# A change to a kernel

A Trainium2 kernel in raw Bass. Each change is traced through the code before it is run; then its result is given, and at the end why.

## The inputs

From the reference program:

~~~python
D_MODEL = 1024
BATCH = 1
SEQ = 512
DEPTH = 4
N_MIXERS = 3
EPS = 1e-6
N_GLA = (DEPTH + 2) // 3
N_SGU = (DEPTH + 1) // 3
N_FOX = DEPTH // 3
GLA_HEADS = 4
GLA_DK = D_MODEL // (2 * GLA_HEADS)
GLA_DV = D_MODEL // GLA_HEADS
GLA_KD = GLA_HEADS * GLA_DK
GLA_VD = GLA_HEADS * GLA_DV
GLA_RANK = 16
GLA_NORMALIZER = 16.0
GLA_CHUNK = 64
GLA_IN = 2 * GLA_KD + 2 * GLA_VD + GLA_RANK
SGU_WIDTH = D_MODEL
SGU_GROUPS = 4
SGU_GDIM = SGU_WIDTH // SGU_GROUPS
SGU_CHUNK = 128
SGU_IN = 3 * SGU_WIDTH
FOX_HEADS = 16
FOX_DH = 64
FOX_AD = FOX_HEADS * FOX_DH
FOX_BLOCK = 128
FOX_IN = 4 * FOX_AD + FOX_HEADS
FORGET_BIAS_INIT = 2.0
DEPTH_2 = 2
N_MIXERS_2 = 2
NEG_INF = -1e30
MIX_WIDTH = D_MODEL
TOK_WIDTH = 3 * MIX_WIDTH // 4
MEM_WIDTH = MIX_WIDTH // 4
DILATED_GROUPS = ((128, 1), (512, 4), (2048, 16))
ATT_HEAD_DIM = 64
ATT_HEADS = TOK_WIDTH // ATT_HEAD_DIM
HEADS_PER_GROUP = ATT_HEADS // len(DILATED_GROUPS)
BAND_BLOCK = 64
REL_BUCKETS = 32
REL_MAX_DIST = 1024
def setup_inputs(seed=0):
    out = dict(first_inputs(seed))
    for name, value in second_inputs(seed + 1).items():
        if name != "x":
            out[name + "_2"] = value
    return out
def setup_inputs(seed=0):
    import zlib
    import numpy as np
    out = dict(_drawn_inputs(seed))
    spreads = {}
    factors = {'fox_b_f': 75.176, 'dn_out_norm_2': 19.72, 'fox_g_q': 3.718, 'fox_g_k': 3.915}
    for name, (base, spread) in spreads.items():
        noise = np.random.default_rng([zlib.crc32(name.encode()), seed]).standard_normal(out[name].shape)
        drawn = base * np.exp(spread * noise) if base else spread * noise
        out[name] = jnp.asarray(drawn.astype(out[name].dtype))
    for name, factor in factors.items():
        out[name] = (out[name] * factor).astype(out[name].dtype)
    return out
~~~

## The kernel

This version passes the check below. Parts that the changes do not touch are left out, as marked.

~~~python
import itertools
from contextlib import ExitStack
import concourse.bass as bass
from concourse import mybir
F32 = mybir.dt.float32
F32R = mybir.dt.float32r
I8 = mybir.dt.int8
BF16 = mybir.dt.bfloat16
ALU = mybir.AluOpType
ACT = mybir.ActivationFunctionType
AX = mybir.AxisListType.X
P = 128
S = 512
TT = S // P
# ... lines 15 to 22 left out
GH, GDK, GDV = 4, 128, 256
# ... lines 24 to 26 left out
FH, FD = 16, 64
AH, AHG = 12, 4
DILS = (1, 4, 16)
HALF = 64
NBUCKET, MAXDIST = 32, 1024
MH, MD, ML = 4, 64, 256
NH = 6
# ... lines 34 to 41 left out
def program(nc, io, out):
    ctx = ExitStack()
    with ctx:
# ... lines 45 to 50 left out
        PS = ctx.enter_context(nc.psum_tensor("PS", [P, 8, 512], F32))
# ... lines 52 to 63 left out
        ident = sb("ident", [P, P])
        ones = sb("ones", [P, P])
        vrows = sb("vrows", [P, P])
        vcols = sb("vcols", [P, P])
        eps = sb("eps", [P, 1])
# ... lines 69 to 87 left out
        def then_dve(ins):
            own["dve"] += 1
            ins.then_inc(dve_own, 1)
            nc.vector.wait_ge(dve_own, own["dve"])
# ... lines 92 to 347 left out
        start = region("start", xn=([P, TT, D],), mod=([P, 4, 4 * BW],), pad=([P, 2, BW],), tabs=([NBUCKET + 1, 3, 512],),
                       rows=([AHG, 3, 512],), table=([NBUCKET + 1, AH],))
# ... lines 350 to 456 left out
        def pre_act_cols(q, scale, nt, place):
            for k in range(KT):
# ... lines 459 to 462 left out
                nc.scalar.activation(hf[:, k % 2, 0:nt * P], place(k), ACT.Identity, scale=scale[:, k:k + 1],
                                     bias=0.0).then_inc(q.pre.hf, 1)
# ... lines 465 to 589 left out
        def trans_act(cur, nxt, L):
            a = nc.scalar
            n0 = TT * L
            def squares(t):
# ... lines 594 to 600 left out
                a.activation(stat[:, 28 + t:29 + t], stat[:, 16 + t:17 + t], ACT.Sqrt, bias=eps[:]).then_inc(trans.sd, 1)
            def xsquares(t):
# ... lines 603 to 609 left out
                a.activation(stat[:, 8 + t:9 + t], stat[:, t:t + 1], ACT.Sqrt, bias=eps[:]).then_inc(trans.sdx, 1)
            def spread(t):
# ... lines 612 to 616 left out
                for k in range(KT):
                    ins = a.activation(tmp[:, k * P:(k + 1) * P], PS[:, 2 * t + k // 4, (k % 4) * P:(k % 4 + 1) * P],
                                       ACT.Identity, scale=nxt.scale[:, k:k + 1],
                                       bias=nxt.bias[:, k:k + 1] if nxt.bias is not None else 0.0)
# ... lines 621 to 655 left out
        def trans_dve(cur, nxt, L):
            v = nc.vector
            n0 = TT * L
            def post(t):
# ... lines 660 to 670 left out
                v.tensor_tensor(x[:, t, :], x[:, t, :], y, ALU.add).then_inc(x_done, 1)
# ... lines 672 to 712 left out
        def gla_layer(i, j):
# ... lines 714 to 762 left out
            def pe():
                pe_ = nc.tensor
                def part(b, forms, c):
# ... lines 766 to 864 left out
            def act():
# ... lines 866 to 871 left out
                a.activation(r.qT[:], PS[:, 4:8, :], ACT.Copy, scale=float(GDK) ** -0.5).then_inc(ps_evac, 1)
# ... lines 873 to 880 left out
                a.activation(z_, z_, ACT.Ln, bias=1.0).then_inc(q.lab, 1)
# ... lines 882 to 894 left out
                def squares(g):
                    a.wait_ge(q.o, g + 1)
                    for t in range(TT):
                        then_act(a.activation(ajunk[:, 0:GDV], PS[:, 5 + t // 2, (t % 2) * GDV:(t % 2 + 1) * GDV], ACT.Square,
                                              scale=float(GDV) ** -0.5, accum_out=stat[:, 40 + t:41 + t]))
                    a.activation(stat[:, 44:48], stat[:, 40:44], ACT.Sqrt, bias=eps[:]).then_inc(q.rstd, 1)
                for h, g in heads:
                    for l in range(NE):
                        c = NE * g + l
                        a.wait_ge(q.e, c + 1)
                        a.activation(r.E[:, c % 2, :], r.E[:, c % 2, :], ACT.Exp, scale=1 / 16).then_inc(q.ex, 1)
# ... lines 906 to 918 left out
                        if l == 2:
# ... lines 920 to 923 left out
                            a.activation(r.dec[:], b_(h).rearrange("p (t s) -> p t s", t=TT)[:, :, P - 1], ACT.Exp,
                                         scale=1 / 16).then_inc(q.dec, 1)
                            a.activation(r.QX[:], b_(h), ACT.Exp, scale=1 / 16).then_inc(q.dec, 1)
# ... lines 927 to 935 left out
            def pool():
                p = nc.gpsimd
                pool_mod(i + 1, 28)
                for h, g in heads:
                    p.wait_ge(q.b_done, g + 1)
                    bt = b_(h).rearrange("p (t s) -> p t s", t=TT)
                    for l in range(NE):
# ... lines 943 to 951 left out
                        if l == 0:
                            p.tensor_tensor(e.rearrange("p (t s) -> p t s", t=TT),
                                            bt[:, :, P - 1:P].to_broadcast([P, TT, P]), bt, ALU.subtract).then_inc(q.e, 1)
# ... lines 955 to 966 left out
            def dve():
# ... lines 968 to 1009 left out
                for h, g in heads:
                    def copy_level(l):
                        c = NE * g + l
                        v.wait_ge(*((q.pe_e, c + 1) if l else (q.dg, g + 1)))
                        mask = ident[:].bitcast(mybir.dt.int32) if l == 0 else lvl[:, l - 1, :]
# ... lines 1015 to 1070 left out
        def sgu_layer(i, j):
# ... lines 1072 to 1100 left out
            def pe():
# ... lines 1102 to 1107 left out
                def part(b, c0, c1):
# ... lines 1109 to 1129 left out
                t_.matmul(PS[:, 5, :], ones[:], r.wsT[:].rearrange("p g t -> p (g t)"), start=True, stop=True).then_inc(q.wsT, 1)
                part(Z0, 2, 4)
                t_.wait_ge(q.vn, TT)
# ... lines 1133 to 1136 left out
                t_.wait_ge(q.gated, 4)
# ... lines 1138 to 1140 left out
                t_.wait_ge(q.gated, KT)
            def act():
                a = nc.scalar
                for n, b in enumerate(wb):
# ... lines 1145 to 1156 left out
                    if b is V1:
                        a.wait_ge(q.st_done, 1)
                        a.activation(r.rs[:], r.mv[:, :, 1], ACT.Sqrt).then_inc(q.lsd, 1)
            def pool():
                def mask():
# ... lines 1162 to 1165 left out
            def dve():
                v = nc.vector
                def mixed(k):
# ... lines 1169 to 1173 left out
                    v.tensor_tensor(r.usT[:, k, :], r.usT[:, k, :], h, ALU.mult).then_inc(q.gated, 1)
# ... lines 1175 to 1185 left out
                v.tensor_scalar(r.mv[:, :, 1], r.mv[:, :, 1], EPS, None, ALU.add).then_inc(q.st_done, 1)
# ... lines 1187 to 1191 left out
                for t in range(TT):
                    vt = r.v[:, t, :]
                    v.tensor_scalar(vt, vt, r.mv[:, t, 0:1], r.mv[:, t, 1:2], ALU.subtract, ALU.mult).then_inc(q.vn, 1)
# ... lines 1195 to 1210 left out
                v.wait_ge(q.gated, 4)
# ... lines 1212 to 1221 left out
                v.wait_ge(q.gated, KT)
# ... lines 1223 to 1236 left out
        def norm_heads(base, n_tiles, per, bank, banks, sums, sq, tile, gain, rows_at, spread):
            nr = per * n_tiles
            W = P // per
            rr, rhi, rlo = (z[0:nr] for z in rows_at)
            def pe():
                t_ = nc.tensor
                for n in range(n_tiles):
                    t_.wait_ge(lens.sq, base.sq + n + 1)
                    t_.matmul(PS[0:nr, bank, :], sums[:, nr - per * n:2 * nr - per * n], sq(n), start=n == 0,
                              stop=n == n_tiles - 1).then_inc(lens.sum, 1)
                t_.wait_ge(lens.rows, base.rows + 1)
# ... lines 1248 to 1252 left out
            def act(src):
                for n in range(n_tiles):
                    if n >= 2:
                        nc.scalar.wait_ge(lens.sum, base.sum + n - 1)
                    nc.scalar.activation(sq(n), src(n), ACT.Square, scale=float(W) ** -0.5 if per == 2 else 1.0).then_inc(lens.sq, 1)
                nc.scalar.wait_ge(lens.sum, base.sum + n_tiles)
                nc.scalar.activation(rr, PS[0:nr, bank, :], ACT.Sqrt, bias=eps[0:nr]).then_inc(lens.root, 1)
            def dve():
                v = nc.vector
                v.wait_ge(lens.root, base.root + 1)
                then_dve(v.reciprocal(rr, rr))
                then_dve(v.tensor_copy(rhi, rr))
                v.tensor_tensor(rlo, rr, rhi.bitcast(F32), ALU.subtract).then_inc(lens.rows, 1)
# ... lines 1266 to 1270 left out
        def fox_layer(i, j):
# ... lines 1272 to 1278 left out
            r = region(f"fox{j}", qT=([P, KT, S],), kT=([P, KT, S],), v=([P, TT, D],), szT=([P, KT, S],),
                       FR=([P, 4, S],), cm=([P, P],),
                       mask=([P, P], BF16), unit=([P, P], BF16), sums=([P, 4 * FH],), gains=([P, 8],),
# ... lines 1282 to 1304 left out
            def load():
# ... lines 1306 to 1321 left out
                for h in range(FH):
                    if h >= 4:
                        sp.wait_ge(q.ttr, 2 * TT * (h // 2 - 1))
                    sp.dma_start(r.FR[:, h % 4, :], bass.AP(decay_rows.tensor, h * S, [[0, P], [1, S]])).then_inc(FR_in[h % 4], 16)
                for n in range(ob.first + NS, ob.last + 1):
                    sp_chunk(n)
            def pe():
# ... lines 1329 to 1339 left out
                def scores(u):
                    for u2 in (u, u + 1):
                        h, t = units[u2]
                        rows = slice(FD * (h % 2), FD * (h % 2) + FD)
# ... lines 1344 to 1349 left out
                    for u2 in (u, u + 1):
                        t_.matmul(PS[:, u2 % 3, t * P:n], r.unit[:], r.mask[:], start=False, stop=True).then_inc(q.sc, 1)
# ... lines 1352 to 1359 left out
                def values(u):
# ... lines 1361 to 1365 left out
                    for k in range(t + 1):
                        for u2 in (u, u + 1):
                            h = units[u2][0]
                            rows = slice(FD * (h % 2), FD * (h % 2) + FD)
# ... lines 1370 to 1383 left out
            def act():
# ... lines 1385 to 1402 left out
                a.activation(z, z, ACT.Ln, bias=1.0).then_inc(q.lz, 1)
# ... lines 1404 to 1410 left out
                for u, (h, t) in enumerate(units):
                    a.wait_ge(q.ttr, u + 1)
                    p = pb(u)[:, 0:(t + 1) * P]
                    a.activation(p, p, ACT.Exp, scale=-1.0, bias=r.st[:, u % 3, 0:1], accum_out=r.st[:, u % 3, 1:2]).then_inc(q.ex, 1)
# ... lines 1415 to 1429 left out
            def dve():
# ... lines 1431 to 1445 left out
                v.tensor_tensor_scan(r.F, r.FR[0:FH, 1, :], r.F, 0.0, ALU.mult, ALU.add).then_inc(q.F_done, 1)
# ... lines 1447 to 1449 left out
                v.tensor_copy(r.mask[:], r.cm[:]).then_inc(q.cmb, 1)
                nh.dve()
                def scale(u):
# ... lines 1453 to 1464 left out
                for u, (h, t) in enumerate(units):
# ... lines 1466 to 1471 left out
                    v.tensor_tensor_reduce(out=pb(u)[:, 0:n], in0=PS[:, u % 3, 0:n], in1=r.FR[:, h % 4, 0:n], scale=-1.0,
                                           scalar=-NEG, op0=ALU.add, op1=ALU.min, accum_out=r.st[:, u % 3, 0:1]).then_inc(q.ttr, 1)
# ... lines 1474 to 1495 left out
        def softmax_units(units, u0, s0, p0, buf):
# ... lines 1497 to 1538 left out
            def act(out_view, between=None):
# ... lines 1540 to 1549 left out
                for u, w in enumerate(units):
                    a.wait_ge(su.ttr, w.u + 1)
                    p = Pb[:, w.u % 3, 0:w.n]
                    a.activation(p, p, ACT.Exp, scale=-1.0, bias=w.nm, accum_out=w.den).then_inc(su.ex, 1)
# ... lines 1554 to 1563 left out
            def dve(between=None):
                v = nc.vector
                def scale(w):
# ... lines 1567 to 1572 left out
                for u, w in enumerate(units):
# ... lines 1574 to 1576 left out
                    v.tensor_tensor_reduce(out=Pb[:, w.u % 3, 0:w.n], in0=PS[:, w.u % 3, 0:w.n], in1=w.bias, scale=-1.0,
                                           scalar=-NEG, op0=ALU.add, op1=ALU.min, accum_out=w.nm).then_inc(su.ttr, 1)
# ... lines 1579 to 1584 left out
        def memory_units(r):
            units = []
            for pair in range(MH // 2):
                for t, e in itertools.product(range(TT), range(2)):
                    h = 2 * pair + e
                    rows = slice(MD * e, MD * e + MD)
# ... lines 1591 to 1598 left out
        def att_layer(l):
# ... lines 1600 to 1636 left out
            for pair in range(AH // 2):
                for t, e in itertools.product(range(TT), range(2)):
                    h = 2 * pair + e
                    g, hh = h // AHG, h % AHG
                    rows = slice(64 * e, 64 * e + 64)
                    if g == 0:
                        lo, hi = max(t - 1, 0), min(t + 2, TT)
                        k = r.qk[rows, 6 + h // 2, lo * P:hi * P]
                        bias = r.B0[:, hh, (lo - t + 1) * P:(hi - t + 1) * P]
                        tiles = range(lo, hi)
                    else:
                        k = ORDER[g](r.qk[rows, 6 + h // 2, :], t)
                        bias = (r.B1, r.B2)[g - 1][:, hh, :]
# ... lines 1650 to 1682 left out
            def pe():
                t_ = nc.tensor
                def part(b, forms, c0, c1):
# ... lines 1686 to 1729 left out
                def natural_order():
                    for t in range(TT):
                        mm = t_.matmul(PS[:, 7, 64 * t:64 * t + 64], hf[:, 1, t * P:(t + 1) * P], r.nd[:, :, AHG:AH, :], start=True, stop=True)
                    mm.then_inc(q.rt, 1)
# ... lines 1734 to 1761 left out
            def act():
                a = nc.scalar
                a.wait_ge(band_out, 16 * AH)
                for h in range(AH):
                    g, hh = h // AHG, h % AHG
                    dst = (r.B0, r.B1, r.B2)[g][:, hh, :]
                    off = 127 if g == 0 else 255
                    n = 3 * P if g == 0 else P
                    a.dma_start(dst, bass.AP(scr[h].tensor, off, [[511, P], [1, n]])).then_inc(q.toe, 16)
# ... lines 1771 to 1775 left out
                a.activation(dst, src, ACT.Copy, scale=0.125).then_inc(ps_evac, 1)
# ... lines 1777 to 1801 left out
                def between(u):
# ... lines 1803 to 1806 left out
                    if u == NU + 2:
                        a.wait_ge(q.e1, 1)
                        a.activation(r.Ex, r.Ex, ACT.Exp, scale=-1.0).then_inc(q.e2, 1)
# ... lines 1810 to 1817 left out
            def dve():
# ... lines 1819 to 1828 left out
                def lowest():
                    v.wait_ge(q.rt, 1)
# ... lines 1831 to 1933 left out
        def dn_layer(l):
            q = sig("dn", "conv gdve gact gcol mask gr prep eg D Dx nt at "
                    "vte qg ti head root ve rm free")
            q.nrm = lens.nrm
            UN = FH * TT + AH * TT + 2 * MH * TT
            B = Group(xm=UN, pc=UN, xe=UN, te=UN, tm=UN, ym=UN, ve=0, sd=FH * TT + 2 * MH * TT,
                                rm=0, vm=0, sm=AH // 2, rr=AH // 2, os=KT * (DEPTH + 1), kte=0)
            q.xm, q.pc, q.xe, q.te, q.tm, q.ym = su.sc, su.ttr, su.ex, su.pts, su.pt, su.pv
# ... lines 1942 to 1946 left out
            HP = NH
            NL = len(LEVELS)
            r, f_, m_, d_ = overlays(
                "dn", dict(qkvT=([P, 3 * HP, S],), szT=([P, HP, S],), oT=([P, 2, S],), low=([P, TT, 24],),
                           par=([P, 2, 12],), z=([P, TT, 12],), g=([P, TT, 12],), beta=([P, TT, 12],), nbeta=([P, TT, 12],),
                           G=([P, 2, TT, NH],), nE=([P, 2, TT, NH],), L=([P, TT, 12],), eL=([P, TT, 12],),
                           kd=([P, TT, 12],), eps=([P, 1],), tri=([P, 2, P],), cm=([P, 2, P],), zr=([P, P], F32R), sums=([P, 4 * NH],)),
                dict(xn=([P, 2, D],), raw=([P, 2, D],)),
# ... lines 1955 to 1961 stand in the diff
            q.xn = region("dnx", xn=([P, TT, D],)).xn
            mem_raw, mem_n = f_.raw[:], f_.xn[:]
            tile = lambda n: r.qkvT[:, HP * (n % 2) + n // 2, :]
            nh = norm_heads(Group(sq=L0, sum=2 * L0, root=1, rows=1, nrm=L0), 2 * NH, 1, 2, (0, 1), r.sums,
                            lambda n: d_.AT[:, 0, n % 2, :], tile, lambda n: 1.0 if n % 2 else float(P) ** -0.5,
                            (d_.TT[:, 0, 0, :], hT_hi[:, 5, :], hT_lo[:, 5, :]),
                            lambda n: identr[0:2 * NH, n:n + 1].to_broadcast([2 * NH, P]))
# ... lines 1969 to 1977 left out
            q.modulated, q.scale, q.bias = None, vcol("mix_pre", KT), None
# ... lines 1979 to 1987 left out
            def cs(c):
                return slice(c * P, (c + 1) * P)
# ... lines 1990 to 1998 left out
            def invert_pe(h, lv, hop):
# ... lines 2000 to 2002 left out
                if hop < 2:
                    t_.wait_ge(q.pc, joined(h, lv - 1, g))
                    if lv == 1 and g == 0:
                        t_.wait_ge(q.te, B.te + h + 1)
                    for c in (2 * g, 2 * g + 1):
                        mm = t_.matmul(PS[:, g, P * (c % 2):P * (c % 2) + P], NT[:, cs(c)], mixed(Tm, lv, c), start=True, stop=True)
                    if lv < NL - 1:
                        for c in (2 * g, 2 * g + 1):
                            mm = t_.matmul(PS[:, g, 256 + P * (c % 2):256 + P * (c % 2) + P], M[:, cs(c)], mixed(TTh, lv, c),
                                           start=True, stop=True)
                    mm.then_inc(q.xm, 1)
                else:
                    t_.wait_ge(q.xe, B.xe + nth(h, lv, g))
# ... lines 2016 to 2020 left out
                        mm = t_.matmul(PS[:, 2 + g, 256 + P * (c % 2):256 + P * (c % 2) + P], XZ[:, g, P * (c % 2):P * (c % 2) + P],
                                       mixed(TTh, lv, c), start=True, stop=True)
                    mm.then_inc(q.ym, 1)
            def decay_pe(n, d):
                t_ = nc.tensor
# ... lines 2026 to 2032 stand in the diff
                mm.then_inc(q.gr, 1)
            def products_pe(n, m):
                t_ = nc.tensor
                if m == 0:
                    t_.wait_ge(q.eg, 2 * n + 2)
                for c in range(TT):
                    mm = t_.matmul(PS[:, (7, 4)[m], cs(c)], r.qkvT[:, HP + n, cs(c)], r.qkvT[:, (HP + n, n)[m], cs(c)], start=True, stop=True)
                mm.then_inc(q.prep, 1)
            def rows_pe(n, m):
                t_ = nc.tensor
                if m:
                    t_.wait_ge(q.vte, n + 1)
# ... lines 2045 to 2050 stand in the diff
                for c in range(TT):
                    mm = t_.transpose(PS[:, 7, cs(c)], NTs[n % 2][:, cs(c)], ident[:])
                mm.then_inc(q.tm, 1)
            def recur_pe(h, c, hop):
                t_ = nc.tensor
                for d in range(2):
                    cc = cs(c if d == 0 else TT - 1 - c)
                    i = (TT * h + c) * 2 + d
                    j = ((TT - 1) * h + c - 1) * 2 + d
# ... lines 2060 to 2066 stand in the diff
                        if c:
                            t_.wait_ge(q.sd, B.sd + j + 1)
                            t_.matmul(PS[:, 4 + d, 0:P], r.qkvT[:, HP + h, cc], d_.S[:, d, :], start=True, stop=True).then_inc(q.rm, 1)
                            qg = r.qkvT[:, h, cc] if d == 0 else d_.qg[:, h % 2, cc]
                            t_.matmul(PS[:, 6, cc], d_.S[:, d, :], qg, start=False, stop=False)
                    elif hop == 1:
                        if c:
                            t_.wait_ge(q.rr, B.rr + j + 1)
                        elif d == 0:
                            t_.wait_ge(q.pc, joined(h, NL - 1, 1))
                            t_.wait_ge(q.at, 2 * h + 2)
                            t_.wait_ge(q.kte, B.kte + h + 1)
                        rhs = d_.r[:, d, :] if c else d_.v[:, h % 2, cc]
                        t_.matmul(PS[:, 4 + d, P:2 * P], d_.TT[:, h % 2, 1 - d, cc], rhs, start=True, stop=True).then_inc(q.vm, 1)
                    else:
                        t_.wait_ge(q.ve, B.ve + i + 1)
                        if c < TT - 1:
                            kd = r.qkvT[:, 2 * HP + h, cc] if d == 0 else d_.ks[:, h % 2, cc]
                            t_.matmul(PS[:, 4 + d, 2 * P:3 * P], kd, d_.vn[:, d, :], start=True, stop=True).then_inc(q.sm, 1)
                        mm = t_.matmul(PS[:, 6, cc], d_.vn[:, d, :], d_.AT[:, h % 2, d, cc], start=False, stop=c == TT - 1 and d == 1)
                        if c == TT - 1 and d == 1:
                            mm.then_inc(q.head, 1)
            def pe():
# ... lines 2090 to 2106 left out
                t_.wait_ge(q.mask, 4)
                for d in range(2):
                    t_.matmul(PS[:, 7, 24 * d:24 * d + 24], r.tri[:, d, :], r.g[:, :, NH * d:NH * d + NH], start=True, stop=True)
                t_.matmul(PS[:, 7, 48:96], ones[:], r.g[:], start=True, stop=True).then_inc(q.gcol, 1)
                mem.pe([(q.mask, 4)])
# ... lines 2112 to 2114 left out
                decay_pe(0, 0)
                decay_pe(0, 1)
                t_.wait_ge(q.nrm, L0 + 2 * NH)
# ... lines 2118 to 2122 left out
                for h in range(NH + 1):
                    n = h + 1
                    for lv in range(1, NL):
                        for hop in range(4):
                            if h < NH:
# ... lines 2128 to 2133 stand in the diff
                                if lv == 5 and hop == 1:
                                    products_pe(n, 1)
                                    rows_pe(n, 0)
# ... lines 2137 to 2151 stand in the diff
            def act():
                a = nc.scalar
                for n, b in zip(kinds, wb):
                    act_feed(ahead(b))
                    a.wait_ge(w_used, b.last + 1)
# ... lines 2157 to 2165 left out
                    elif n == 5:
                        dst, src = evac_pair(b, 0, 4, r.szT[:, 2:6, :])
                        a.activation(dst, src, ACT.Silu).then_inc(ps_evac, 1)
                    else:
                        a.activation(m_.qm[:], PS[:, s:s + 2, :], ACT.Copy, scale=0.125).then_inc(ps_evac, 1)
# ... lines 2171 to 2176 left out
                a.activation(r.g[:], r.g[:], ACT.Ln, bias=1.0).then_inc(q.gact, 1)
# ... lines 2178 to 2191 left out
                def decay_act(n, d):
# ... lines 2193 to 2196 left out
                    a.activation(d_.eb[:] if d else ajunk[:], PS[:, 7, :], ACT.Exp).then_inc(q.eg, 1)
                    a.activation(decay(n, d), decay(n, d), ACT.Exp).then_inc(q.Dx, 1)
                def values_act(n):
                    a.wait_ge(q.prep, 4 * n + 3)
                    a.activation(d_.v[:, n % 2, :], PS[:, 5, :], ACT.Copy).then_inc(q.vte, 1)
                def upright_act(n):
                    a.wait_ge(q.tm, B.tm + n + 1)
                    a.wait_ge(q.at, 2 * n + 1)
                    a.activation(Ms[n % 2], PS[:, 7, :], ACT.Copy).then_inc(q.te, 1)
                def keys_act(n):
                    a.wait_ge(q.prep, 4 * n + 4)
                    for d in range(2):
                        kd = (r.qkvT[:, 2 * HP + n, :], d_.ks[:, n % 2, :])[d]
                        for c in range(TT):
                            ins = a.activation(kd[:, cs(c)], PS[:, 5, cs(c)], ACT.Identity,
                                               scale=r.kd[:, c, NH * d + n:NH * d + n + 1])
                    ins.then_inc(q.kte, 1)
                def recur_act(k, step):
                    for d in range(2):
                        c = step if d == 0 else TT - 1 - step
                        a.wait_ge(q.vm, B.vm + (TT * k + step) * 2 + d + 1)
                        a.activation(d_.vn[:, d, :], PS[:, 4 + d, P:2 * P], ACT.Identity,
                                     scale=r.beta[:, c, NH * d + k:NH * d + k + 1]).then_inc(q.ve, 1)
# ... lines 2220 to 2224 left out
                for h in range(NH + 1):
                    n = h + 1
                    for lv in range(1, NL):
                        if h < NH:
                            for g in range(2):
                                m = 512 if lv < NL - 1 else 256
                                a.wait_ge(q.xm, B.xm + nth(h, lv, g))
# ... lines 2232 to 2234 left out
                        if n < NH:
                            if lv == 2 or lv == 3:
                                decay_act(n, lv - 2)
                            if lv == 5:
                                values_act(n)
# ... lines 2240 to 2253 stand in the diff
                p.wait_ge(*q.region_free)
                p.dma_start(r.par[:, 0, :], bass.AP(io["dn_a_log_2"].tensor, 0, [[0, P], [1, 12]])).then_inc(mem_x.landed, 16)
                p.dma_start(r.par[:, 1, :], bass.AP(io["dn_dt_bias_2"].tensor, 0, [[0, P], [1, 12]])).then_inc(mem_x.landed, 16)
                p.dma_start(mem_raw, io["mem_2"].rearrange("a (t p) d -> p (a t) d", p=P)).then_inc(mem_x.landed, 16)
                p.memset(r.eps[:], EPS)
                p.memset(m_.zero[:], 0.0)
                p.memset(m_.mst[:], 0.0).then_inc(q.mask, 1)
# ... lines 2261 to 2263 left out
                ins.then_inc(q.mask, 1)
                for d, sgn in ((0, 1), (1, -1)):
# ... lines 2266 to 2269 left out
                    p.affine_select(out=r.cm[:, d, :], in_=r.cm[:, d, :], compare_op=ALU.is_ge, fill=NEG, base=0,
                                    pattern=[[sgn, P]], channel_multiplier=-sgn).then_inc(q.mask, 1)
                p.wait_ge(su.po, 10)
                for n in range(NH):
                    if n >= 2:
                        p.wait_ge(q.xm, B.xm + nth(n - 2, NL - 1, 1))
                    for d in range(2):
                        ins = p.tensor_copy(Tms[n % 2][:, d, :].rearrange("p (c s) -> p c s", c=TT),
# ... lines 2278 to 2284 stand in the diff
                        ins = p.tensor_copy(d_.TT[:, n % 2, d, :].rearrange("p (c s) -> p c s", c=TT),
                                            ident[:].unsqueeze(1).to_broadcast([P, TT, P]))
                    ins.then_inc(q.ti, 1)
                    p.wait_ge(q.eg, 2 * n + 2)
                    p.wait_ge(q.nrm, L0 + 2 * n + 1)
                    p.tensor_tensor(d_.qg[:, n % 2, :], d_.eb[:], r.qkvT[:, n, :], ALU.mult).then_inc(q.qg, 1)
# ... lines 2291 to 2293 left out
            def dve():
# ... lines 2295 to 2297 left out
                for n, b in zip(kinds, wb):
# ... lines 2299 to 2303 left out
                    for tap in (2, 0, 1, 3, 4):
                        o = tap - CONV // 2
                        lo, hi = max(0, -o), S - max(0, o)
# ... lines 2307 to 2325 left out
                for d in range(2):
                    v.tensor_tensor(r.z[:, :, NH * d:NH * d + NH], r.low[:, :, 12 * d:12 * d + NH],
                                    r.par[:, 1:2, NH * d:NH * d + NH].to_broadcast([P, TT, NH]), ALU.add).then_inc(q.gdve, 1)
# ... lines 2329 to 2332 left out
                then_dve(v.scalar_tensor_tensor(out=r.g[:], in0=r.z[:], scalar=0.0, in1=r.g[:], op0=ALU.max, op1=ALU.add))
                v.tensor_scalar(r.nbeta[:], r.beta[:], -1.0, None, ALU.mult)
                v.scalar_tensor_tensor(out=r.g[:], in0=r.g[:], scalar=-1.0, in1=r.par[:, 0:1, :].to_broadcast([P, TT, 12]),
# ... lines 2336 to 2342 left out
                for d in range(2):
                    ins = v.tensor_tensor(r.kd[:, :, NH * d:NH * d + NH], r.L[:, :, NH * d:NH * d + NH], r.G[:, d, :, :], ALU.subtract)
# ... lines 2345 to 2350 left out
                v.wait_ge(q.nrm, L0 + 2 * NH)
                def decay_dve(n, d):
                    v.wait_ge(q.gr, 2 * n + d + 1)
                    for c in range(TT):
                        ins = v.scalar_tensor_tensor(out=decay(n, d)[:, cs(c)], in0=PS[:, 7, cs(c)],
# ... lines 2356 to 2391 stand in the diff
                    for g in range(2):
                        v.wait_ge(q.ym, B.ym + nth(h, lv, g))
                        new = [PS[:, 2 + g, m:m + 256].rearrange("p (c b h s) -> p c b h s", c=2, h=2, s=s) for m in (0, 256)]
                        if lv < NL - 1:
                            v.copy_predicated(mixed(Tms[h % 2], lv, 2 * g, 2), mask, new[0])
                        v.copy_predicated(mixed(d_.TT[:, h % 2], lv, 2 * g, 2), mask, new[1]).then_inc(q.pc, 1)
                def residual_dve(k, step):
                    for d in range(2):
                        c = step if d == 0 else TT - 1 - step
                        v.wait_ge(q.rm, B.rm + ((TT - 1) * k + step - 1) * 2 + d + 1)
                        v.scalar_tensor_tensor(out=d_.r[:, d, :], in0=PS[:, 4 + d, 0:P], scalar=r.nE[:, d, c, k:k + 1],
                                               in1=d_.v[:, k % 2, cs(c)], op0=ALU.mult, op1=ALU.add).then_inc(q.rr, 1)
                def state_dve(k, step):
                    for d in range(2):
                        c = step if d == 0 else TT - 1 - step
                        j = ((TT - 1) * k + step) * 2 + d
                        v.wait_ge(q.sm, B.sm + j + 1)
                        new = PS[:, 4 + d, 2 * P:3 * P]
                        if step == 0:
                            v.tensor_copy(d_.S[:, d, :], new).then_inc(q.sd, 1)
                        else:
                            v.wait_ge(q.sd, B.sd + j - 1)
                            v.scalar_tensor_tensor(out=d_.S[:, d, :], in0=d_.S[:, d, :],
                                                   scalar=r.eL[:, c, NH * d + k:NH * d + k + 1], in1=new,
                                                   op0=ALU.mult, op1=ALU.add).then_inc(q.sd, 1)
# ... lines 2417 to 2462 stand in the diff
                    v.tensor_tensor(hT_lo[:, 6 + n, :], r.oT[:, n, :], hT_hi[:, 6 + n, :].bitcast(F32), ALU.subtract).then_inc(q.os, 1)
            return Group(q=q, load=load, pe=pe, act=act, pool=pool, dve=dve)
        LAYER = [lambda: gla_layer(0, 0), lambda: sgu_layer(1, 0), lambda: fox_layer(2, 0),
                 lambda: gla_layer(3, 1), lambda: att_layer(4), lambda: ffn_layer(5, 0),
                 lambda: dn_layer(6), lambda: ffn_layer(7, 1)]
# ... lines 2468 to 2547 left out
~~~

## The check

Each version is built for the chip and then run in the instruction-level simulator with its race detector on. The run must end, and the outputs must be finite and agree with the reference within bounds. A version can fail by a data race, a semaphore race, a deadlock, NaN or inf, wrong values, a read of memory that it has not written, or a refusal by the build. The simulator fills memory that was never written with NaN and refuses most reads of bytes that still belong to an earlier tile. The race detector takes semaphore waits and drains, with what follows from them, as order. Queue order serves between TensorE's matmuls and transposes, except in the row-tile case below; on another engine it does not order a compute instruction's write after an earlier compute instruction's read, whatever the distance. It also counts as data races, when nothing orders them, two engines on one PSUM bank and 32-partition quadrant, reads included; two matmuls from different row tiles of one tiling mode into one bank and quadrant; and two Pool instructions in which different Q7 cores both read or both write the same 16 partitions, the cores being counted from each operand's start partition. A wait on an engine's compute instruction covers its earlier compute instructions. Most reads of SBUF or PSUM bytes last written under another tensor's name are refused, padding included.

## Change 1, to the kernel above

~~~diff
--- before.py
+++ after.py
@@ -1955,7 +1955,7 @@
                 dict(hi=([P, KT, ML], F32R), lo=([P, KT, ML], F32R), qm=([P, 2, S],), mk=([P, 2, ML],), mv=([P, 2, ML],), zero=([P, ML],), P=([P, 3, ML],),
                      PT=([P, 2, ML],), mst=([P, 4, 4],)),
                 dict(v=([P, 2, S],), TT=([P, 2, 2, S],), AT=([P, 2, 2, S],), qg=([P, 2, S],), ks=([P, 2, S],),
-                     W=([P, S],), eb=([P, S],), S=([P, 2, P],), r=([P, 2, P],), vn=([P, 2, P],), sq=([P, S],)))
+                     W=([P, S],), eb=([P, S],), S=([P, 2, P],), r=([P, 2, P],), vn=([P, 2, P],), sq=([P, S],), rt=([P, TT],)))
             NTs, Ms = (d_.W[:], hT_a[:, 5, :]), (hT_b[:, 4, :], hT_b[:, 5, :])
             Tms, XZ = (hT_a[:, 6:8, :], hf), hT_b[:, 6:8, :]
             decay = lambda n, d: hT_a[:, 4, :] if d else Ms[n % 2]
@@ -2026,7 +2026,7 @@
                 if d:
                     t_.wait_ge(q.eg, 2 * n + 1)
                 elif n >= 3:
-                    t_.wait_ge(q.root, 2 * n - 4)
+                    t_.wait_ge(q.free, 2 * n - 4)
                 for c in range(TT):
                     mm = t_.matmul(PS[:, 7, cs(c)], r.g[:, c, NH * d + n:NH * d + n + 1].to_broadcast([P, P]),
                                    r.tri[:, d, :], start=True, stop=True)
@@ -2045,6 +2045,21 @@
                 for c in range(TT):
                     mm = t_.transpose(PS[:, 5, cs(c)], r.qkvT[:, (2 * HP + n, HP + n)[m], cs(c)], ident[:])
                 mm.then_inc(q.prep, 1)
+            def sums_pe(k):
+                t_ = nc.tensor
+                t_.wait_ge(q.root, 3 * k + 1)
+                t_.wait_ge(q.free, 2 * k + 1)
+                for c in range(TT):
+                    mm = t_.matmul(PS[:, 6, c:c + 1], d_.sq[:, cs(c)], ones[:, 0:1], start=True, stop=True)
+                mm.then_inc(q.head, 1)
+            def spread_pe(k):
+                t_ = nc.tensor
+                t_.wait_ge(q.root, 3 * k + 3)
+                if k < NH - 2:
+                    t_.wait_ge(q.te, B.te + k + 3)
+                for c in range(TT):
+                    mm = t_.matmul(PS[:, 7, cs(c)], d_.rt[:, c:c + 1].to_broadcast([P, P]), ident[:], start=True, stop=True)
+                mm.then_inc(q.head, 1)
             def upright_pe(n):
                 t_ = nc.tensor
                 t_.wait_ge(q.nt, n + 1)
@@ -2060,7 +2075,7 @@
                     if hop == 0:
                         if c == 0 and d == 0:
                             if h:
-                                t_.wait_ge(q.free, h)
+                                t_.wait_ge(q.root, 3 * h - 1)
                             t_.matmul(PS[:, 6, :], r.zr[0:1, :], r.zr[0:1, 0:1].to_broadcast([1, S]), start=True, stop=False)
                         if c == 1 and d == 0:
                             t_.wait_ge(q.qg, 2 * h + 2)
@@ -2128,6 +2143,10 @@
                                 invert_pe(h, lv, hop)
                             if h and lv <= TT and hop:
                                 recur_pe(h - 1, lv - 1, hop - 1)
+                            if h >= 2 and lv == 1 and hop == 1:
+                                spread_pe(h - 2)
+                            if h and lv == 6 and hop == 1:
+                                sums_pe(h - 1)
                             if n < NH:
                                 if lv == 4 and hop == 2:
                                     products_pe(n, 0)
@@ -2137,15 +2156,12 @@
                                 if lv == 6 and hop == 1:
                                     rows_pe(n, 1)
                         if n < NH:
-                            if lv == 2 or lv == 3:
-                                decay_pe(n, lv - 2)
+                            if lv == 1 or lv == 2:
+                                decay_pe(n, lv - 1)
                             if lv == 5:
                                 upright_pe(n)
-                        if h and lv == 6:
-                            t_.wait_ge(q.root, 2 * h - 1)
-                            if n < NH:
-                                t_.wait_ge(q.te, B.te + n + 1)
-                            t_.matmul(PS[:, 7, :], ones[:], d_.sq[:], start=True, stop=True).then_inc(q.head, 1)
+                    if h == NH:
+                        spread_pe(h - 1)
                 t_.wait_ge(q.os, B.os + KT)
             def conv_done(n):
                 return 20 * (n + 1) if n < 4 else 90
@@ -2240,14 +2256,14 @@
                             if lv == 6:
                                 upright_act(n)
                                 keys_act(n)
+                        if h and lv == 6:
+                            a.wait_ge(q.head, 3 * h - 1)
+                            a.activation(d_.rt[:], PS[:, 6, 0:TT], ACT.Sqrt, scale=1.0 / P, bias=r.eps[:]).then_inc(q.root, 1)
                         if h and lv == TT:
-                            a.wait_ge(q.head, 2 * h - 1)
+                            a.wait_ge(q.head, 3 * h - 2)
                             if h > 1:
                                 a.wait_ge(q.os, B.os + h - 1)
                             a.activation(d_.sq[:], PS[:, 6, :], ACT.Square).then_inc(q.root, 1)
-                        if h and lv == 6:
-                            a.wait_ge(q.head, 2 * h)
-                            a.activation(d_.sq[:], PS[:, 7, :], ACT.Sqrt, scale=1.0 / P, bias=r.eps[:]).then_inc(q.root, 1)
             def pool():
                 p = nc.gpsimd
                 pool_gain(l, io["norm_mix_post_2"][1:2])
@@ -2278,7 +2294,7 @@
                                             ident[:].unsqueeze(1).to_broadcast([P, TT, P]))
                     ins.then_inc(q.ti, 1)
                     if n >= 2:
-                        p.wait_ge(q.head, 2 * n - 3)
+                        p.wait_ge(q.head, 3 * n - 5)
                     elif n == 0:
                         p.wait_ge(q.nrm, L0 + 1)
                     for d in range(2):
@@ -2356,36 +2372,38 @@
                                                      scalar=r.G[:, d, c, n:n + 1], in1=r.cm[:, d, :],
                                                      op0=ALU.subtract, op1=ALU.add)
                     ins.then_inc(q.D, 1)
-                def weigh_dve(n):
+                def weigh_dve(n, d):
                     W = NTs[n % 2]
-                    v.wait_ge(q.Dx, 2 * n + 1)
+                    v.wait_ge(q.Dx, 2 * n + d + 1)
                     for c in range(TT):
-                        ins = v.tensor_scalar(W[:, cs(c)], decay(n, 0)[:, cs(c)], r.nbeta[:, c, n:n + 1], None, ALU.mult)
+                        if d == 0:
+                            ins = v.tensor_scalar(W[:, cs(c)], decay(n, 0)[:, cs(c)], r.nbeta[:, c, n:n + 1], None, ALU.mult)
+                        else:
+                            ins = v.scalar_tensor_tensor(out=W[:, cs(c)], in0=decay(n, 1)[:, cs(c)],
+                                                         scalar=r.nbeta[:, c, NH + n:NH + n + 1], in1=W[:, cs(c)],
+                                                         op0=ALU.mult, op1=ALU.add)
                     then_dve(ins)
-                    v.wait_ge(q.Dx, 2 * n + 2)
-                    for c in range(TT):
-                        ins = v.scalar_tensor_tensor(out=W[:, cs(c)], in0=decay(n, 1)[:, cs(c)],
-                                                     scalar=r.nbeta[:, c, NH + n:NH + n + 1], in1=W[:, cs(c)],
-                                                     op0=ALU.mult, op1=ALU.add)
-                    then_dve(ins)
-                def products_dve(n):
+                def keys_dve(n):
                     v.wait_ge(q.prep, 4 * n + 1)
                     v.tensor_tensor(NTs[n % 2], NTs[n % 2], PS[:, 7, :], ALU.mult).then_inc(q.nt, 1)
+                def queries_dve(n):
                     v.wait_ge(q.prep, 4 * n + 2)
                     for d in range(2):
                         v.tensor_tensor(d_.AT[:, n % 2, d, :], decay(n, d), PS[:, 4, :], ALU.mult).then_inc(q.at, 1)
-                def neighbours_dve(n):
+                def neighbours_dve(n, side):
                     mask = lvl[:, 0, :].rearrange("p (b h) -> p b h", h=2).unsqueeze(1).to_broadcast([P, TT, P // 2, 2])
-                    v.wait_ge(q.ti, 2 * n + 2)
-                    v.wait_ge(q.nt, n + 1)
+                    if side == 0:
+                        v.wait_ge(q.ti, 2 * n + 2)
+                        v.wait_ge(q.nt, n + 1)
+                        into, off = d_.TT[:, n % 2], NTs[n % 2]
+                    else:
+                        v.wait_ge(q.te, B.te + n + 1)
+                        into, off = Tms[n % 2], Ms[n % 2]
                     for e in range(2):
-                        rows = d_.TT[:, n % 2, e, :].rearrange("p (c b h) -> p c b h", c=TT, h=2)[:, :, :, e]
-                        v.copy_predicated(rows, mask[:, :, :, e], NTs[n % 2].rearrange("p (c b h) -> p c b h", c=TT, h=2)[:, :, :, e])
-                    v.wait_ge(q.te, B.te + n + 1)
-                    for e in range(2):
-                        rows = Tms[n % 2][:, e, :].rearrange("p (c b h) -> p c b h", c=TT, h=2)[:, :, :, e]
-                        ins = v.copy_predicated(rows, mask[:, :, :, e], Ms[n % 2].rearrange("p (c b h) -> p c b h", c=TT, h=2)[:, :, :, e])
-                    ins.then_inc(q.pc, 1)
+                        rows = into[:, e, :].rearrange("p (c b h) -> p c b h", c=TT, h=2)[:, :, :, e]
+                        ins = v.copy_predicated(rows, mask[:, :, :, e], off.rearrange("p (c b h) -> p c b h", c=TT, h=2)[:, :, :, e])
+                    if side:
+                        ins.then_inc(q.pc, 1)
                 def level_dve(h, lv):
                     s = LEVELS[lv]
                     mask = lvl[:, lv, :].rearrange("p (b h s) -> p b h s", h=2, s=s).unsqueeze(1).to_broadcast([P, 2, P // (2 * s), 2, s])
@@ -2417,46 +2435,59 @@
                 def gate_dve(k, part):
                     gated = r.szT[:, k, :]
                     if part == 0:
-                        v.wait_ge(q.root, 2 * k + 1)
+                        v.wait_ge(q.root, 3 * k + 1)
                         v.scalar_tensor_tensor(out=gated, in0=PS[:, 6, :], scalar=conv_cols[:, NCONV - 1:NCONV],
                                                in1=gated, op0=ALU.mult, op1=ALU.mult).then_inc(q.free, 1)
                     elif part == 1:
-                        v.wait_ge(q.root, 2 * k + 2)
-                        then_dve(v.reciprocal(d_.sq[:], d_.sq[:]))
+                        v.wait_ge(q.root, 3 * k + 2)
+                        v.reciprocal(d_.rt[:], d_.rt[:]).then_inc(q.root, 1)
+                    elif part == 2:
+                        v.wait_ge(q.head, 3 * k + 3)
+                        v.wait_ge(q.free, 2 * k + 1)
+                        v.tensor_tensor(gated, gated, PS[:, 7, :], ALU.mult).then_inc(q.free, 1)
                     else:
-                        v.wait_ge(q.free, k + 1)
-                        then_dve(v.tensor_tensor(gated, gated, d_.sq[:], ALU.mult))
+                        v.wait_ge(q.free, 2 * k + 2)
                         then_dve(v.tensor_copy(hT_hi[:, k, :], gated))
                         v.tensor_tensor(hT_lo[:, k, :], gated, hT_hi[:, k, :].bitcast(F32), ALU.subtract).then_inc(q.os, 1)
                         v.wait_ge(q.os, B.os + k + 1)
                 for d in range(2):
                     decay_dve(0, d)
-                weigh_dve(0)
-                products_dve(0)
-                neighbours_dve(0)
+                for d in range(2):
+                    weigh_dve(0, d)
+                keys_dve(0)
+                queries_dve(0)
+                for side in range(2):
+                    neighbours_dve(0, side)
                 for h in range(NH + 1):
                     n, k = h + 1, h - 1
                     for lv in range(1, NL):
-                        if n < NH and (lv == 3 or lv == 4):
-                            decay_dve(n, lv - 3)
                         if h and 2 <= lv <= TT:
                             residual_dve(k, lv - 1)
-                        if h and lv == 5:
-                            gate_dve(k, 0)
+                        if h >= 2 and lv <= 2:
+                            gate_dve(k - 1, lv + 1)
+                        if n < NH:
+                            if lv == 2 or lv == 3:
+                                decay_dve(n, lv - 2)
+                            if lv == 4 or lv == 5:
+                                weigh_dve(n, lv - 4)
+                            if lv == 5:
+                                keys_dve(n)
+                            if lv == 6:
+                                neighbours_dve(n, 0)
                         if h < NH:
                             level_dve(h, lv)
                         if h and lv < TT:
                             state_dve(k, lv - 1)
-                        if h >= 2 and lv <= 2:
-                            gate_dve(k - 1, lv)
+                        if h and lv == 5:
+                            gate_dve(k, 0)
                         if n < NH:
-                            if lv == 4:
-                                weigh_dve(n)
                             if lv == 5:
-                                products_dve(n)
+                                queries_dve(n)
                             if lv == 6:
-                                neighbours_dve(n)
-                for part in (1, 2):
+                                neighbours_dve(n, 1)
+                        if h and lv == 6:
+                            gate_dve(k, 1)
+                for part in (2, 3):
                     gate_dve(NH - 1, part)
                 for n in range(2):
                     then_dve(v.tensor_copy(hT_hi[:, 6 + n, :], r.oT[:, n, :]))
~~~

### Trace

1. The diff, hunk by hunk.
- `rt=([P, TT],)` joins `d_`, 16 bytes per partition.
- `decay_pe` waits on `q.free` at 2n-4.
- New `sums_pe` (bank 6, columns 0 to 3) and `spread_pe` (bank 7), both incrementing `q.head`.
- `recur_pe` waits on `q.root` at 3h-1.
- PE loop: the spread is at lv 1 hop 1, the sums at lv 6 hop 1, and decays move to lv 1 and 2. The ones-by-`sq` matmul into bank 7 is removed with its `q.root` and `q.te` waits. A last spread follows h = 6.
- ACT: Sqrt goes from bank 6 to `d_.rt`, and the head counts change to three per head.
- Pool waits on head at 3n-5.
- DVE: helpers are split, gate parts become 0 to 3, and the loop is reordered.

2. Counts of `q.head`. Only PE increments it: `recur_pe` last (3k+1), `sums_pe` (3k+2), `spread_pe` (3k+3). Program order for k=0: recur at h=1 lv 4, sums at h=1 lv 6, spread at h=2 lv 1 hop 1. Head 1's final matmul comes at h=2 lv 4, count 4. For k=5: 16 and 17 at h=6, then `if h == NH: spread_pe(h - 1)` gives 18. Square waits 3h-2 = 3k+1, Sqrt waits 3h-1 = 3k+2, gate part 2 waits 3k+3, and Pool waits 3(n-2)+1, the final matmul of head n-2. All agree.

3. Counts of `q.root`. ACT gives 3k+1 and 3k+2; DVE's reciprocal gives 3k+3. Could Square of k+1 overtake that reciprocal and make the count ambiguous? Square of k+1 needs head 3k+4, which PE reaches after `spread_pe(k)`, and that waits `q.root, 3 * k + 3`. So every increment is ordered behind the previous one despite the two engines.

4. Counts of `q.free`. DVE alone: part 0 gives 2k+1 at h=k+1 lv 5, part 2 gives 2k+2 at h=k+2 lv 1. `decay_pe(n,0)` for n=3 (h=2) waits 2, part 2 of head 0; for n=5 it waits 6, part 2 of head 2. These are the last bank 7 readers of `spread_pe(n-3)`.

5. Bank 6. `sums_pe` overwrites columns that Square and gate part 0 read. It waits root 3k+1 and free 2k+1, so both reads are complete. Sqrt then reads columns 0 to 3 after head 3k+2. The next zeroing matmul of head h waits 3h-1 = 3(h-1)+2, the Sqrt itself; the Sqrt's head wait already implies the DVE read. Four `start=True` writes in one bank only clear bits, as the Trainium skill's PSUM page says, and nothing accumulates on them. Data of column 0 survives the later three starts.

6. Bank 7 for the spread. At h=2, k=0, the last content is `upright_pe(2)`, read by `upright_act(2)`, whose `q.te` count is B.te+3, exactly k+3. At h=5, k=3, it is B.te+6. At h=6, k=4, no te wait is made; the last content is spread 3, read by part 2 of head 3 at h=5 lv 1. Root 15 is the reciprocal at h=5 lv 6, a later DVE instruction, so that read is covered. The same holds for spread 5: root 18 follows part 2 of head 4 at h=6 lv 1.

7. Earlier decays for n=1 and 2, which have no free wait. At h=0 lv 1, bank 7 held `upright_pe(0)`; `invert_pe(0,1,0)` has already waited `q.te, B.te + h + 1`. At h=1 the count is B.te+2, head 1. The keys' DVE read precedes `q.nt`, which upright awaited. The bank is free both times.

8. Does the earlier `decay_dve` overwrite live SBUF? `decay(n,1)` is `hT_a[:, 4, :]` for every head, last read by `queries_dve(n-1)`. Queue order alone would not protect it. `decay_dve(n,1)` waits gr 2n+2; that matmul waited eg 2n+1, whose activation follows the D count of `decay_dve(n,0)`, a later DVE instruction than the queries. The line linking eg and D falls in omitted 2193 to 2196, but the in-place Exp needs D in any working version, and those lines are unchanged. `decay(n,0)` is `Ms[n % 2]`, last used by head n-2, whose inversion ended before `decay_pe(n,0)`; gr covers PE. DVE's own old reads lie behind completed counts of the intervening head.

9. Split helpers. `weigh_dve` ends in `then_dve` for each d, so the read-modify-write and `keys_dve` see finished `W`. `queries_dve` now runs after `level_dve(h,5)`: bank 4 stays untouched until recur hop 1 of the next h, which waits `q.at, 2 * h + 2`. `upright_act(n)` still waits at 2n+1 before overwriting `Ms`. `neighbours_dve(n,0)` waits ti 2n+2 and nt n+1. Side 1 alone increments `pc`, one per head as before and still after level 6, so `joined` keeps its numbers, and it covers side 0 as an earlier DVE instruction.

10. `d_.rt` and `d_.sq`. Sqrt writes all of `rt` first, under its own name; reciprocal waits root 3k+2; spread waits 3k+3. Sqrt of k+1 needs head 3k+5, past spread k. `sq` is written by Square k+1 after head 3k+4, past sums k. The space total cannot be formed from the printed lines; growth is 16 bytes.

11. Arithmetic. `sums_pe` gives out[s] = sum over partitions of sq[p,s], position s on partitions. Sqrt with scale 1/128 and eps, then reciprocal. `spread_pe` gives out[m,s] = sum_p rt[p,c]·ident[p,s] = rt[s,c] on every m. Same factor as before. Both matmuls are fp32, K=128, writing PSUM; the broadcast stationary has the same form as `r.g`.

12. Gate chain. Part 0 (free 2k+1), part 2 waits it and multiplies by bank 7, part 3 waits 2k+2 and splits. The tail `for part in (2, 3)` handles k=5 after part 1 at h=6 lv 6.

13. Cycles. h=2 lv 1: DVE part 2 blocks before `level_dve(2,1)` until PE hop 1's spread. PE needs `pc` of neighbours, te 3, root 2 and root 3, all from h=1. PE then meets `decay_pe(3,0)`, freed by part 2. lv 2: `decay_dve(3,0)` needs gr from the end of lv 1; PE's `decay_pe(3,1)` needs eg from ACT at lv 2, needing D, which precedes `level_dve(2,2)`. lv 5: DVE keys need prep from lv 4 hop 2; gate 0 needs Square at ACT lv 4; queries need prep at lv 5 hop 1. lv 6: side 0 needs Pool after head 3n-5, issued at lv 4; sums needs free from lv 5; part 1 needs Sqrt, after upright and keys on ACT, whose PE sources precede. No cycle appears, and at h=6 there are fewer waits.

14. Weighing. No fault follows. The riskiest access is spread 4 into bank 7 without a te or free wait; `t_.wait_ge(q.root, 3 * k + 3)` closes it through DVE completion. Residual risk sits in omitted lines around `decay_act` and Pool. The forecast is that the version will pass.

Verdict before the run: it passes the check (chance of passing: 85 in 100).

### Result

The version passed the check. It also gave the right result on a Trainium2 chip.

## Why change 1 passed

A near version failed with a data race:

~~~text
PsumBankConflict: PSUM bank conflict (core 0): Activation READ(PS) and the earlier PE WRITE(PS) both use PSUM bank 0, partitions 0-31, and nothing orders them: the earlier instruction is PE instruction #8828 and engine Activation is only synchronized with PE instructions through #8822.
Prior Instruction I-15522 :  PE Matmult out=[dt.float32@PS_set+259:[[4096, 128], [1, 1]]] in=[dt.float32@ones_set:[[128, 128], [1, 1]], dt.float32@dn_sq_set+384:[[512, 128], [1, 128]]] start_tensor_calc=True stop_tensor_calc=True tile_size=(128, 128) tile_position=(0, 0)  update:S[dn_head]++1
[cut]
~~~

From that version to this one:

~~~diff
--- before.py
+++ after.py
@@ -2049,6 +2049,7 @@
                 t_ = nc.tensor
                 t_.wait_ge(q.root, 3 * k + 1)
+                t_.wait_ge(q.free, 2 * k + 1)
                 for c in range(TT):
-                    mm = t_.matmul(PS[:, 0, 256 + c:257 + c], d_.sq[:, cs(c)], ones[:, 0:1], start=True, stop=True)
+                    mm = t_.matmul(PS[:, 6, c:c + 1], d_.sq[:, cs(c)], ones[:, 0:1], start=True, stop=True)
                 mm.then_inc(q.head, 1)
             def spread_pe(k):
@@ -2075,5 +2076,5 @@
                         if c == 0 and d == 0:
                             if h:
-                                t_.wait_ge(q.free, 2 * h - 1)
+                                t_.wait_ge(q.root, 3 * h - 1)
                             t_.matmul(PS[:, 6, :], r.zr[0:1, :], r.zr[0:1, 0:1].to_broadcast([1, S]), start=True, stop=False)
                         if c == 1 and d == 0:
@@ -2258,5 +2259,5 @@
                         if h and lv == 6:
                             a.wait_ge(q.head, 3 * h - 1)
-                            a.activation(d_.rt[:], PS[:, 0, 256:256 + TT], ACT.Sqrt, scale=1.0 / P, bias=r.eps[:]).then_inc(q.root, 1)
+                            a.activation(d_.rt[:], PS[:, 6, 0:TT], ACT.Sqrt, scale=1.0 / P, bias=r.eps[:]).then_inc(q.root, 1)
                         if h and lv == TT:
                             a.wait_ge(q.head, 3 * h - 2)
~~~

The easiest place to break is where the `sums_pe` columns live. Banks are contested whole, per 32-partition quadrant, whichever columns are used: the message applies this rule and the Trainium skill's PSUM page states it.

The near version wrote `PS[:, 0, 256 + c:257 + c]` at lv 6. The PE instruction in its message, at `PS_set+259` reading `dn_sq_set+384`, is the c = 3 matmul. The Activation read is not named. It is likely the evacuation of the inversion product that `invert_pe` writes into bank g = 0. That read waits only for `q.xm` from hop 0, while the sums follow at hop 1, and nothing orders the two.

Here the sums go to `PS[:, 6, c:c + 1]`. Bank 6's earlier readers are Square and gate part 0. `t_.wait_ge(q.root, 3 * k + 1)` covers the first and the added `t_.wait_ge(q.free, 2 * k + 1)` the second. The Sqrt reads after `q.head` 3k+2. The next head's zeroing matmul waits `q.root, 3 * h - 1`, which is the previous head's Sqrt. The near version's `q.free, 2 * h - 1` there would not cover the Sqrt; bank 6 with that old wait is not run.

The trace in hindsight. Step 5 decided it: both readers of bank 6 are complete before the sums, and the Sqrt before the next zeroing matmul. One reason in step 9 is false. Bank 4 is next written in loop h+1 by `recur_pe` for head h, and its `q.at, 2 * h + 2` counts head h's queries, while `queries_dve(n)` with n = h+1 brings `q.at` to 2h+4. What orders that write behind the read is `t_.wait_ge(q.pc, joined(h, NL - 1, 1))` in the same branch: `level_dve(h, 6)` comes after `queries_dve(n)` on DVE, so the step's conclusion stands. Recounted: head 3k+1, 3k+2, 3k+3; root ends at 18; `decay_pe` waits free 2 for n = 3 and 6 for n = 5; Pool's 3n-5 is head n-2's last matmul. Step 8 rested on left-out lines for the wait on D. The space total in step 10 was left unformed. The simulator pass settles both doubts for the check, as well as the cycle doubt of step 13; the chip run gave the right result.

To carry over. When a small matmul result is moved into spare columns of a PSUM bank, list every other engine's access to that whole bank and quadrant, and find the wait that orders each one before the write or after it, and the result's own reader before the bank's next reuse.
